# Head grouping and PSUM placement in the prompt attention of layer 1

A Trainium2 kernel in Tile, reviewed for correctness before it was run.

## The reference

~~~python
import jax, jax.numpy as jnp
from jax import lax
import numpy as np
D_MODEL = 1024
BATCH = 1
SEQ = 128
DEPTH = 2
DEC_BATCH = 1
DEC_SEQ = 256
PAST_LEN = 128
GRID_W = 64
N_EVEN = (DEPTH + 1) // 2
N_ODD = DEPTH // 2
H_A = 4
DK_A = 128
DV_A = 128
H_B = 4
DK_B = 128
DV_B = 128
SHORT_CONV = 5
C_CONV = H_B * (2 * DK_B + DV_B)
CHUNK = 32
H_C = 16
HD_C = 64
KH_MAX = 8
KW = 16
QBW = 16
KBW = QBW + KW
Q_BLOCK = 128
D_FF = 4 * D_MODEL
EPS = 1e-6
NEG_INF = -1e30
_AB_SIZES = (H_A * DK_A, H_A * DK_A, H_A * DK_A, H_A * DV_A, H_A * DV_A,
             C_CONV, H_B * DV_B, H_B, H_B, H_B, H_B)
D_IN_AB = 3 * H_A * DK_A + 2 * H_A * DV_A + C_CONV + H_B * DV_B + 4 * H_B
D_MIX_AB = H_A * DV_A + H_B * DV_B
kernel_name = 'hybrid_hgrn2_gdn_natten_prefix_dit'
def _split(x, sizes):
    offs, acc = [], 0
    for s in sizes[:-1]:
        acc += s
        offs.append(acc)
    return jnp.split(x, offs, axis=-1)
def _rmsnorm(x, g):
    x32 = x.astype(jnp.float32)
    y = x32 * lax.rsqrt(jnp.mean(x32 * x32, axis=-1, keepdims=True) + EPS)
    return (y * g.astype(jnp.float32)).astype(x.dtype)
def _l2norm(x):
    return x * lax.rsqrt(jnp.sum(x * x, axis=-1, keepdims=True) + EPS)
def _heads(x, h):
    b, t, _ = x.shape
    return x.reshape(b, t, h, -1).transpose(0, 2, 1, 3)
def _merge(x):
    b, h, t, d = x.shape
    return x.transpose(0, 2, 1, 3).reshape(b, t, h * d)
def _modulation(cond, w, b):
    m = jax.nn.silu(cond) @ w + b
    return jnp.split(m[:, None, :], 6, axis=-1)
def _short_conv(x, w):
    return lax.conv_general_dilated(
        x, w.astype(x.dtype), window_strides=(1,),
        padding=[(SHORT_CONV // 2, SHORT_CONV // 2)],
        dimension_numbers=('NWC', 'WIO', 'NWC'), feature_group_count=x.shape[-1])
def _gla_chunked(q, k, v, log_f, s0):
    b, h, t, _ = q.shape
    n = t // CHUNK
    rs = lambda a: a.reshape(b, h, n, CHUNK, a.shape[-1])
    q, k, v, log_f = rs(q), rs(k), rs(v), rs(log_f)
    g = jnp.cumsum(log_f, axis=3)
    tri = jnp.tril(jnp.ones((CHUNK, CHUNK), bool))[:, :, None]
    diff = g[:, :, :, :, None, :] - g[:, :, :, None, :, :]
    decay = jnp.where(tri, jnp.exp(jnp.where(tri, diff, 0.0)), 0.0)
    attn = jnp.einsum('bhntd,bhnsd,bhntsd->bhnts', q, k, decay)
    o_intra = jnp.einsum('bhnts,bhnsv->bhntv', attn, v)
    g_last = g[:, :, :, -1:, :]
    u = jnp.einsum('bhnsd,bhnsv->bhndv', k * jnp.exp(g_last - g), v)
    a_chunk = jnp.exp(g_last[:, :, :, 0])
    def step(s, inp):
        a_n, u_n = inp
        return a_n[..., None] * s + u_n, s
    s_final, s_before = lax.scan(step, s0, (jnp.moveaxis(a_chunk, 2, 0), jnp.moveaxis(u, 2, 0)))
    s_before = jnp.moveaxis(s_before, 0, 2)
    o_inter = jnp.einsum('bhntd,bhndv->bhntv', q * jnp.exp(g), s_before)
    return (o_intra + o_inter).reshape(b, h, t, -1), s_final
def _gated_delta_chunked(q, k, v, glog, beta, s0):
    b, h, t, _ = q.shape
    n = t // CHUNK
    rs = lambda a: a.reshape(b, h, n, CHUNK, a.shape[-1])
    q, k, v = rs(q), rs(k), rs(v)
    g = jnp.cumsum(glog.reshape(b, h, n, CHUNK), axis=-1)
    beta = beta.reshape(b, h, n, CHUNK)
    tri = jnp.tril(jnp.ones((CHUNK, CHUNK), bool))
    strict = jnp.tril(jnp.ones((CHUNK, CHUNK), bool), -1)
    diff = g[..., :, None] - g[..., None, :]
    L = jnp.where(tri, jnp.exp(jnp.where(tri, diff, 0.0)), 0.0)
    kb = k * beta[..., None]
    A = jnp.where(strict, jnp.einsum('bhntd,bhnsd->bhnts', kb, k) * L, 0.0)
    T = jnp.eye(CHUNK, dtype=A.dtype) + A
    u = lax.linalg.triangular_solve(T, v * beta[..., None], left_side=True, lower=True, unit_diagonal=True)
    w = lax.linalg.triangular_solve(T, kb * jnp.exp(g)[..., None], left_side=True, lower=True, unit_diagonal=True)
    attn = jnp.where(tri, jnp.einsum('bhntd,bhnsd->bhnts', q, k) * L, 0.0)
    qg = q * jnp.exp(g)[..., None]
    g_last = g[..., -1]
    kdec = k * jnp.exp(g_last[..., None] - g)[..., None]
    def step(s, inp):
        u_n, w_n, attn_n, qg_n, kdec_n, gl_n = inp
        v_new = u_n - jnp.einsum('bhtd,bhdv->bhtv', w_n, s)
        o_n = jnp.einsum('bhtd,bhdv->bhtv', qg_n, s) + jnp.einsum('bhts,bhsv->bhtv', attn_n, v_new)
        s = jnp.exp(gl_n)[..., None, None] * s + jnp.einsum('bhsd,bhsv->bhdv', kdec_n, v_new)
        return s, o_n
    xs = tuple(jnp.moveaxis(a, 2, 0) for a in (u, w, attn, qg, kdec, g_last))
    s_final, o = lax.scan(step, s0, xs)
    return jnp.moveaxis(o, 0, 2).reshape(b, h, t, -1), s_final
def _mixer_ab(h, w_in, w_out, lb, conv_w, a_log, dt_bias, gn_a, gn_b, s_hgrn, s_gdn):
    f32 = jnp.float32
    q_a, f_fw, f_bw, i_a, g_a, qkv_b, g_b, a_fw, a_bw, b_fw, b_bw = _split(h @ w_in, _AB_SIZES)
    lbh = lb.reshape(H_A, 1, DK_A)
    qa = _heads(jax.nn.silu(q_a), H_A).astype(f32) * DK_A ** -0.5
    va = _heads(i_a, H_A).astype(f32)
    s_h = s_hgrn.astype(f32)
    def hgrn_dir(f_raw, s0, flip):
        f = lbh + (1.0 - lbh) * jax.nn.sigmoid(_heads(f_raw, H_A).astype(f32))
        args = [qa, 1.0 - f, va, jnp.log(f)]
        if flip:
            args = [jnp.flip(a, axis=2) for a in args]
        o, s = _gla_chunked(*args, s0)
        return (jnp.flip(o, axis=2) if flip else o), s
    oa_f, sa_f = hgrn_dir(f_fw, s_h[:, 0], False)
    oa_b, sa_b = hgrn_dir(f_bw, s_h[:, 1], True)
    o_a = _rmsnorm(oa_f + oa_b, gn_a) * jax.nn.silu(_heads(g_a, H_A).astype(f32))
    qkv = jax.nn.silu(_short_conv(qkv_b, conv_w))
    q_b, k_b, v_b = _split(qkv, (H_B * DK_B, H_B * DK_B, H_B * DV_B))
    qb = _l2norm(_heads(q_b, H_B).astype(f32)) * DK_B ** -0.5
    kb = _l2norm(_heads(k_b, H_B).astype(f32))
    vb = _heads(v_b, H_B).astype(f32)
    s_g = s_gdn.astype(f32)
    def gdn_dir(a_raw, b_raw, d, s0, flip):
        beta = jax.nn.sigmoid(b_raw.astype(f32)).transpose(0, 2, 1)
        glog = (-jnp.exp(a_log[d].astype(f32))
                * jax.nn.softplus(a_raw.astype(f32) + dt_bias[d].astype(f32))).transpose(0, 2, 1)
        args = [qb, kb, vb, glog, beta]
        if flip:
            args = [jnp.flip(a, axis=2) for a in args]
        o, s = _gated_delta_chunked(*args, s0)
        return (jnp.flip(o, axis=2) if flip else o), s
    ob_f, sb_f = gdn_dir(a_fw, b_fw, 0, s_g[:, 0], False)
    ob_b, sb_b = gdn_dir(a_bw, b_bw, 1, s_g[:, 1], True)
    o_b = _rmsnorm(ob_f + ob_b, gn_b) * jax.nn.silu(_heads(g_b, H_B).astype(f32))
    o = jnp.concatenate([_merge(o_a), _merge(o_b)], axis=-1).astype(h.dtype)
    return (o @ w_out,
            jnp.stack([sa_f, sa_b], axis=1).astype(h.dtype),
            jnp.stack([sb_f, sb_b], axis=1).astype(h.dtype))
def _na_qkv(h, w_qkv, qn, kn):
    q, k, v = jnp.split(h @ w_qkv, 3, axis=-1)
    return _rmsnorm(_heads(q, H_C), qn), _rmsnorm(_heads(k, H_C), kn), _heads(v, H_C)
def _ctx_attention(q, k, v):
    b, h, t, d = q.shape
    qb = jnp.moveaxis(q.reshape(b, h, t // Q_BLOCK, Q_BLOCK, d), 2, 0)
    def blk(qi):
        s = jnp.einsum('bhqd,bhkd->bhqk', qi, k).astype(jnp.float32) * HD_C ** -0.5
        p = jax.nn.softmax(s, axis=-1)
        return jnp.einsum('bhqk,bhkd->bhqd', p.astype(v.dtype), v)
    o = lax.map(blk, qb)
    return jnp.moveaxis(o, 0, 2).reshape(b, h, t, d)
def _na_latent(q, k, v, k_ctx, v_ctx, rpb):
    b, h, t, d = q.shape
    rows = t // GRID_W
    kh = min(KH_MAX, rows)
    ncb = GRID_W // QBW
    qg = q.reshape(b, h, rows, GRID_W, d)
    kg = k.reshape(b, h, rows, GRID_W, d)
    vg = v.reshape(b, h, rows, GRID_W, d)
    qc = np.arange(GRID_W).reshape(ncb, QBW)
    kc0 = np.clip(np.arange(ncb) * QBW - KW // 2, 0, GRID_W - KBW)
    kcols = kc0[:, None] + np.arange(KBW)
    cstart = np.clip(qc - KW // 2, 0, GRID_W - KW)
    col_valid = (kcols[:, None, :] >= cstart[..., None]) & (kcols[:, None, :] < cstart[..., None] + KW)
    col_idx = np.clip(kcols[:, None, :] - qc[:, :, None] + KW - 1, 0, 2 * KW - 2)
    rpb_c = rpb.astype(jnp.float32)[:, :, col_idx]
    scale = HD_C ** -0.5
    def row_block(r):
        rs = jnp.clip(r - kh // 2, 0, rows - kh)
        q_r = lax.dynamic_index_in_dim(qg, r, axis=2, keepdims=False).reshape(b, h, ncb, QBW, d)
        k_r = lax.dynamic_slice_in_dim(kg, rs, kh, axis=2)[:, :, :, kcols]
        v_r = lax.dynamic_slice_in_dim(vg, rs, kh, axis=2)[:, :, :, kcols]
        s_win = jnp.einsum('bhjqd,bhajkd->bhjqak', q_r, k_r).astype(jnp.float32) * scale
        dr_idx = rs + jnp.arange(kh) - r + (KH_MAX - 1)
        bias = jnp.transpose(rpb_c[:, dr_idx], (0, 2, 3, 1, 4))
        s_win = jnp.where(col_valid[:, :, None, :], s_win + bias, NEG_INF).reshape(b, h, ncb, QBW, kh * KBW)
        s_ctx = jnp.einsum('bhjqd,bhld->bhjql', q_r, k_ctx).astype(jnp.float32) * scale
        p = jax.nn.softmax(jnp.concatenate([s_win, s_ctx], axis=-1), axis=-1)
        p_win = p[..., :kh * KBW].reshape(b, h, ncb, QBW, kh, KBW).astype(v.dtype)
        p_ctx = p[..., kh * KBW:].astype(v.dtype)
        o = (jnp.einsum('bhjqak,bhajkd->bhjqd', p_win, v_r)
             + jnp.einsum('bhjql,bhld->bhjqd', p_ctx, v_ctx.astype(v.dtype)))
        return o.reshape(b, h, GRID_W, d)
    o = lax.map(row_block, jnp.arange(rows))
    return jnp.moveaxis(o, 0, 2).reshape(b, h, t, d)
def _mlp(h, w1, w2):
    return jnp.square(jax.nn.relu(h @ w1)) @ w2
def setup_inputs(seed: int = 0) -> dict:
    key = jax.random.key(seed)
    ks = jax.random.split(key, 32)
    nrm = lambda k, shape, s: jax.random.normal(k, shape, jnp.float32) * s
    d = D_MODEL
    return {
        'x_prompt': nrm(ks[0], (BATCH, SEQ, d), 1.0),
        'x_sample': nrm(ks[1], (DEC_BATCH, DEC_SEQ, d), 1.0),
        'state_hgrn': nrm(ks[2], (DEC_BATCH, N_EVEN, 2, H_A, DK_A, DV_A), 0.5),
        'state_gdn': nrm(ks[3], (DEC_BATCH, N_EVEN, 2, H_B, DK_B, DV_B), 0.1),
        'cache_na_k': nrm(ks[4], (DEC_BATCH, N_ODD, H_C, PAST_LEN, HD_C), 1.0),
        'cache_na_v': nrm(ks[5], (DEC_BATCH, N_ODD, H_C, PAST_LEN, HD_C), 1.0),
        'c': nrm(ks[6], (DEC_BATCH, d), 1.0),
        'c_ctx': nrm(ks[7], (d,), 1.0),
        'ada_w': nrm(ks[8], (DEPTH, d, 6 * d), 0.5 * d ** -0.5),
        'ada_b': nrm(ks[9], (DEPTH, 6 * d), 0.02),
        'norm_g': 1.0 + nrm(ks[10], (DEPTH, 2, d), 0.01),
        'w_in_ab': nrm(ks[11], (N_EVEN, d, D_IN_AB), d ** -0.5),
        'w_out_ab': nrm(ks[12], (N_EVEN, D_MIX_AB, d), D_MIX_AB ** -0.5),
        'hgrn_lb': nrm(ks[13], (DEPTH + 1, H_A * DK_A), 0.1),
        'gdn_conv': nrm(ks[14], (N_EVEN, SHORT_CONV, 1, C_CONV), SHORT_CONV ** -0.5),
        'gdn_a_log': jnp.log(jax.random.uniform(ks[15], (N_EVEN, 2, H_B), jnp.float32, 1.0, 8.0)),
        'gdn_dt_bias': nrm(ks[16], (N_EVEN, 2, H_B), 0.1),
        'gn_hgrn': 1.0 + nrm(ks[17], (N_EVEN, DV_A), 0.01),
        'gn_gdn': 1.0 + nrm(ks[18], (N_EVEN, DV_B), 0.01),
        'w_qkv_na': nrm(ks[19], (N_ODD, d, 3 * H_C * HD_C), d ** -0.5),
        'qn_na': 1.0 + nrm(ks[20], (N_ODD, HD_C), 0.01),
        'kn_na': 1.0 + nrm(ks[21], (N_ODD, HD_C), 0.01),
        'rpb_na': nrm(ks[22], (N_ODD, H_C, 2 * KH_MAX - 1, 2 * KW - 1), 0.02),
        'w_out_na': nrm(ks[23], (N_ODD, H_C * HD_C, d), (H_C * HD_C) ** -0.5),
        'w_mlp1': nrm(ks[24], (DEPTH, d, D_FF), d ** -0.5),
        'w_mlp2': nrm(ks[25], (DEPTH, D_FF, d), D_FF ** -0.5),
    }
def reference(x_prompt, x_sample, state_hgrn, state_gdn, cache_na_k, cache_na_v, c,
              c_ctx, ada_w, ada_b, norm_g, w_in_ab, w_out_ab, hgrn_lb, gdn_conv,
              gdn_a_log, gdn_dt_bias, gn_hgrn, gn_gdn, w_qkv_na, qn_na, kn_na, rpb_na,
              w_out_na, w_mlp1, w_mlp2):
    xp, xs = x_prompt, x_sample
    bp = xp.shape[0]
    lbs = jnp.cumsum(jax.nn.softmax(hgrn_lb.astype(jnp.float32), axis=0), axis=0)
    new_hgrn, new_gdn, new_k, new_v = [], [], [], []
    for l in range(DEPTH):
        p_sh1, p_sc1, p_g1, p_sh2, p_sc2, p_g2 = _modulation(c_ctx[None, :], ada_w[l], ada_b[l])
        s_sh1, s_sc1, s_g1, s_sh2, s_sc2, s_g2 = _modulation(c, ada_w[l], ada_b[l])
        hp = _rmsnorm(xp, norm_g[l, 0]) * (1.0 + p_sc1) + p_sh1
        hs = _rmsnorm(xs, norm_g[l, 0]) * (1.0 + s_sc1) + s_sh1
        if l % 2 == 0:
            e = l // 2
            w = (w_in_ab[e], w_out_ab[e], lbs[l], gdn_conv[e], gdn_a_log[e], gdn_dt_bias[e], gn_hgrn[e], gn_gdn[e])
            zh = jnp.zeros((bp, 2, H_A, DK_A, DV_A), jnp.float32)
            zg = jnp.zeros((bp, 2, H_B, DK_B, DV_B), jnp.float32)
            mp, sh_new, sg_new = _mixer_ab(hp, *w, zh, zg)
            ms, _, _ = _mixer_ab(hs, *w, state_hgrn[:, e], state_gdn[:, e])
            new_hgrn.append(sh_new)
            new_gdn.append(sg_new)
        else:
            o = l // 2
            qp, kp, vp = _na_qkv(hp, w_qkv_na[o], qn_na[o], kn_na[o])
            mp = _merge(_ctx_attention(qp, kp, vp)) @ w_out_na[o]
            qs, ks_, vs = _na_qkv(hs, w_qkv_na[o], qn_na[o], kn_na[o])
            ms = _merge(_na_latent(qs, ks_, vs, cache_na_k[:, o], cache_na_v[:, o], rpb_na[o])) @ w_out_na[o]
            new_k.append(kp)
            new_v.append(vp)
        xp = xp + p_g1 * mp
        xs = xs + s_g1 * ms
        hp = _rmsnorm(xp, norm_g[l, 1]) * (1.0 + p_sc2) + p_sh2
        hs = _rmsnorm(xs, norm_g[l, 1]) * (1.0 + s_sc2) + s_sh2
        xp = xp + p_g2 * _mlp(hp, w_mlp1[l], w_mlp2[l])
        xs = xs + s_g2 * _mlp(hs, w_mlp1[l], w_mlp2[l])
    return (xp, xs, jnp.stack(new_hgrn, axis=1), jnp.stack(new_gdn, axis=1),
            jnp.stack(new_k, axis=1), jnp.stack(new_v, axis=1))
_first_inputs = setup_inputs
def setup_inputs(seed=0):
    import zlib
    import numpy as np
    out = dict(_first_inputs(seed))
    spreads = {}
    factors = {'state_hgrn': 24.002,
     'state_gdn': 25.308,
     'cache_na_k': 12.851,
     'norm_g': 3.763,
     'gn_hgrn': 38.355,
     'gn_gdn': 41.341,
     'qn_na': 57.726,
     'kn_na': 51.749,
     'rpb_na': 64.0,
     'cache_na_v': 8.0,
     'gdn_dt_bias': 2.739}
    for name, (base, spread) in spreads.items():
        noise = np.random.default_rng([zlib.crc32(name.encode()), seed]).standard_normal(out[name].shape)
        drawn = base * np.exp(spread * noise) if base else spread * noise
        out[name] = __import__('jax').numpy.asarray(drawn.astype(out[name].dtype))
    for name, factor in factors.items():
        out[name] = (out[name] * factor).astype(out[name].dtype)
    return out
_narrow_inputs = setup_inputs
def setup_inputs(seed=0):
    out = dict(_narrow_inputs(seed))
    wider = {'cache_na_k': 12.0,
     'norm_g': 3.55,
     'gn_hgrn': 7.98,
     'gn_gdn': 7.73,
     'qn_na': 11.44,
     'kn_na': 8.15,
     'rpb_na': 12.0}
    for name, times in wider.items():
        mean = out[name].mean()
        out[name] = (mean + times * (out[name] - mean)).astype(out[name].dtype)
    return out
_drawn_inputs = setup_inputs
def setup_inputs(seed=0):
    import zlib
    import numpy as np
    out = dict(_drawn_inputs(seed))
    spreads = {}
    factors = {}
    for name, (base, spread) in spreads.items():
        noise = np.random.default_rng([zlib.crc32(name.encode()), seed]).standard_normal(out[name].shape)
        drawn = base * np.exp(spread * noise) if base else spread * noise
        out[name] = __import__('jax').numpy.asarray(drawn.astype(out[name].dtype))
    for name, factor in factors.items():
        out[name] = (out[name] * factor).astype(out[name].dtype)
    return out
~~~

## The kernel before

This version failed with a data race:

~~~text
PsumBankConflict: PSUM bank conflict (core 0): PE WRITE(acc_1328_6786) and the earlier PE WRITE(acc_1328_6786) both use PSUM bank 4, partitions 0-31, and nothing orders them: the earlier instruction is PE instruction #3662 and engine PE is only synchronized with PE instructions through #3607. PSUM collision: two Tensor Engine matmuls from different row tiles (stationary operands at SBUF partitions 0 and 64, tiling mode 64x128) write the same PSUM bank quadrant (partitions 0-127 and 0-127) without ordering. The PE array runs different row tiles of one tiling mode concurrently; on trn2 this is NRT error 1004 (PSUM_COLLISION) at 4 or more fp32 columns per matmul and silently wrong sums at 1-2 columns. Order the two with a semaphore wait, or put them on different banks. (neuron-cc's scheduler fences such pairs, in a pass concourse does not run; Tile serializes the accesses to each PSUM bank.)
Prior Instruction I-6787 :  PE Matmult out=[dt.float32@acc_1328_6786_set:[[512, 128], [1, 128]]] in=[dt.float32@m4_1169_5952_set:[[1024, 64], [1, 128]], dt.float32@m12_1167_5950_set:[[3072, 64], [1, 128]]] start_tensor_calc=True stop_tensor_calc=True tile_size=(64, 128) tile_position=(0, 0) 
[cut]
~~~

Parts that the change does not touch are left out, as marked.

~~~python
from contextlib import ExitStack
import numpy as np
import concourse.bass as bass
import concourse.tile as tile
from concourse import mybir
from concourse._compat import with_exitstack
F32 = mybir.dt.float32
F32R = mybir.dt.float32r
U32 = mybir.dt.uint32
AF = mybir.ActivationFunctionType
ALU = mybir.AluOpType
AX = mybir.AxisListType
PSUM = bass.MemoryType.PSUM
DRAM = bass.MemoryType.DRAM
P = 128
D = 1024
KT = 8
NT = 3
T = NT * P
DFF = 4096
EPS = 1e-6
NEG = -1e30
GW = 64
KW = 16
NH = 16
HD = 64
LEVELS = (1, 2, 4, 8, 16, 32, 64)
CONST_NAMES = ["ident", "ones", "le", "ge", "lt", "gt"]
CONST_NAMES += [f"m{L}" for L in LEVELS] + ["sel", "cmask"]
def make_consts():
# ... lines 31 to 49 left out
    m["cmask"] = np.where((b < GW) & ((b < c0) | (b >= c0 + KW)), NEG, 0.0)
    return np.ascontiguousarray(np.stack([m[n].astype(np.float32) for n in CONST_NAMES], axis=1))
class Trunk:
    def __init__(self, ctx, tc, ins, outs, dbg=None):
# ... lines 54 to 58 left out
        self.cp = ec(tc.tile_pool(name="cp", bufs=1))
        self.wp = ec(tc.tile_pool(name="wp", bufs=1))
        self.sp = ec(tc.tile_pool(name="sp", bufs=1))
        self.dp = ec(tc.tile_pool(name="dp", bufs=1, space=DRAM))
        self.pp = ec(tc.tile_pool(name="pp", bufs=1, space=PSUM))
# ... lines 64 to 72 left out
    def sb(self, shape, tag, bufs, dt=F32):
        return self.sp.tile(shape, dt, tag=tag, bufs=bufs, name=self.uid(tag))
# ... lines 75 to 82 left out
    def const(self, shape, name, dt=F32):
        return self.cp.tile(shape, dt, tag=name, name=name)
    def ps(self, shape, tag, bufs):
        return self.pp.tile(shape, F32, tag=tag, bufs=bufs, name=self.uid(tag))
# ... lines 87 to 89 left out
    def slab(self, src, a, b):
        raws = []
        for g in range(2):
            raw = self.wp.tile([P, a // 2, b], F32, tag="raw", bufs=5, name=self.uid("raw"))
# ... lines 94 to 96 left out
    def split_w(self, raws, a, b):
        nc = self.nc
        his, los = [], []
        for raw in raws:
            hi = self.wp.tile([P, a // 2, b], F32R, tag="whi", bufs=3, name=self.uid("whi"))
            lo = self.wp.tile([P, a // 2, b], F32R, tag="wlo", bufs=3, name=self.uid("wlo"))
# ... lines 103 to 107 left out
    def start(self):
# ... lines 109 to 154 left out
        self.lb1 = self.const([P, 4], "lb1")
        nc.vector.tensor_scalar(self.lb1, self.lb, -1.0, 1.0, op0=ALU.mult, op1=ALU.add)
    def ada_block(self, l, nb):
        nc, i = self.nc, self.i
# ... lines 159 to 171 left out
    def ada_fm(self, l, j):
        nc = self.nc
        A = self.const([P, 2, KT], f"A{l}{j}")
        B = self.const([P, 2, KT], f"B{l}{j}")
        g = self.prm[:, 16 + (l * 2 + j) * KT:16 + (l * 2 + j + 1) * KT]
        for kind in range(2):
            for half in range(2):
                mrow = self.ada_block(l, (3 * j + kind) * 2 + half)
                pt = self.ps([P, 4, 2], "tmp", 2)
                for q in range(4):
                    nc.tensor.transpose(pt[:, q, :], mrow[:, q * P:(q + 1) * P], self.c["ident"][0:2, 0:2])
                dst = (B if kind == 0 else A)[:, :, half * 4:half * 4 + 4]
                src = pt.rearrange("p q v -> p v q")
                if kind == 0:
                    nc.vector.tensor_copy(dst, src)
                else:
                    nc.vector.scalar_tensor_tensor(
                        dst, src, 1.0, g[:, half * 4:half * 4 + 4].unsqueeze(1).broadcast_to([P, 2, 4]),
                        op0=ALU.add, op1=ALU.mult)
        return A, B
    def ada_gate_rows(self, l, j):
        nc = self.nc
        scr = self.dp.tile([2, D], F32, tag=f"gs{l}{j}", name=f"gs{l}{j}")
        for half in range(2):
            mrow = self.ada_block(l, (3 * j + 2) * 2 + half)
            nc.scalar.dma_start(scr[:, half * 512:(half + 1) * 512], mrow)
        return scr
    def spread_gate(self, scr):
# ... lines 200 to 273 left out
    def evac_f(self, d, h):
        nc = self.nc
        def f(pg):
            s = self.sb([P, NT, P], "hf", 2)
            nc.scalar.activation(s, pg.rearrange("p (t c) -> p t c", t=NT), AF.Sigmoid)
            nc.vector.tensor_scalar(self.G[:, d, :, h], s, self.lb1[:, h:h + 1], self.lb[:, h:h + 1],
                                    op0=ALU.mult, op1=ALU.add)
        return f
    @staticmethod
# ... lines 283 to 288 left out
    def hgrn_tile(self, t):
        nc = self.nc
        q = self.qa[:, t].rearrange("p h c -> p (h c)")
        Q = self.m4([P, 2, 512])
        K = self.m4([P, 2, 512])
        G = self.G[:, :, t].rearrange("p d h c -> p d (h c)")
        nc.vector.tensor_scalar(K, G, -1.0, 1.0, op0=ALU.mult, op1=ALU.add)
        AT = self.g2([P, 4, P])
        ks = self.g2([P, 512])
        nc.gpsimd.tensor_tensor(ks, K[:, 0], K[:, 1], op=ALU.add)
        pd = self.ps([P, 4, P], "acc", 6)
        for h in range(4):
            c = slice(h * P, (h + 1) * P)
            nc.tensor.matmul(pd[:, h], ks[:, c], q[:, c], start=True, stop=True)
        nc.vector.tensor_mul(AT, pd, self.c["ident"].unsqueeze(1).broadcast_to([P, 4, P]))
        nc.vector.tensor_mul(Q[:, 0], q, G[:, 1])
        nc.vector.tensor_mul(Q[:, 1], q, G[:, 0])
        tot, nt = G, 512
        for L in LEVELS:
            km = self.g2([P, 512])
            nc.scalar.activation(km.rearrange("p (b two l) -> p b two l", two=2, l=L), self.mixed(K, L, False), AF.Copy)
            pm = self.ps([P, 4, P], "acc", 6)
            for h in range(4):
                c = slice(h * P, (h + 1) * P)
                nc.tensor.matmul(pm[:, h], km[:, c], self.mixed(Q[:, :, c], L, False),
                                 start=True, stop=True)
            nc.vector.copy_predicated(AT, self.c[f"m{L}"].bitcast(U32).unsqueeze(1).broadcast_to([P, 4, P]), pm)
            tk = self.mixed(tot, 1, True)
            nb = nt // 2
            bc = lambda ap: ap.broadcast_to([P, nb, 2, L])
# ... lines 319 to 324 left out
            new = self.g2([P, 2, 256])[:, :, :nb]
            pr = tot.rearrange("p d (b two) -> p d b two", two=2)
            nc.vector.tensor_mul(new, pr[:, :, :, 0], pr[:, :, :, 1])
            tot, nt = new, nb
        return AT, Q, K, tot
    def hgrn(self):
# ... lines 331 to 336 left out
        for t in (0, 1, 2):
            AT, Q, K, tot = self.hgrn_tile(t)
            res[t] = (AT, Q, tot)
            for d in range(2):
# ... lines 341 to 348 left out
                for h in range(4):
                    nc.tensor.matmul(pu[:, h], kt[:, h], v[:, t, h * P:(h + 1) * P], start=True, stop=True)
                S = self.g2([P, 4, P])
                if t == 0:
                    nc.vector.tensor_copy(S, pu)
                    nc.sync.dma_start(self.o["state_hgrn"][0, 0, d].rearrange("h k v -> k h v"), S)
                else:
                    for h in range(4):
                        nc.vector.scalar_tensor_tensor(S[:, h], S0[:, d, h], tot[:, d, h:h + 1], pu[:, h],
                                                       op0=ALU.mult, op1=ALU.add)
                    u[d] = S
            if t == 1:
# ... lines 361 to 366 left out
    def hgrn_out(self, t, r, Sf, Sb):
        nc = self.nc
        AT, Q, _ = r
        po = self.ps([P, 4, P], "acc", 6)
        for h in range(4):
            c = slice(h * P, (h + 1) * P)
            nc.tensor.matmul(po[:, h], self.va[:, t, c], AT[:, h], start=True, stop=(Sf is None))
            if Sf is not None:
                nc.tensor.matmul(po[:, h], Sf[:, h], Q[:, 1, c], start=False, stop=False)
                nc.tensor.matmul(po[:, h], Sb[:, h], Q[:, 0, c], start=False, stop=True)
        nc.scalar.activation(self.oT[:, 0:4, t * P:(t + 1) * P], po, AF.Copy)
    def gdn_tiles(self):
        nc, i = self.nc, self.i
# ... lines 380 to 389 left out
    def gates(self, src, hh):
# ... lines 391 to 422 left out
        for dst, m0, m1 in ((self.eg, "le", "ge"), (self.egd, "gt", "lt"), (self.egl, "ones", "ones")):
            pe = self.ps([P, NT, 8], "tmp", 2)
            for d, m in ((0, m0), (1, m1)):
                nc.tensor.matmul(pe[:, :, d * 4:d * 4 + 4], self.c[m], self.glog[:, :, d * 4:d * 4 + 4], start=True, stop=True)
            nc.scalar.activation(dst, pe, AF.Exp)
    def evac_conv(self, n):
        nc = self.nc
        kind, h = n // 4, n % 4
        def f(pg):
# ... lines 432 to 437 left out
            for j in range(1, 5):
                nc.vector.scalar_tensor_tensor(acc, raw[:, j:j + 386], w(j), acc, op0=ALU.mult, op1=ALU.add)
            sg = self.g2([P, 386])
            nc.scalar.activation(sg, acc, AF.Sigmoid)
            if kind < 2:
                dst = self.kq[:, :, h, 1 - kind, :]
            else:
                dst = self.g2([P, NT, P])
            two = lambda x: x[:, 130:386].rearrange("p (t c) -> p t c", t=2)
            nc.gpsimd.tensor_tensor(dst[:, 0], acc[:, :P], sg[:, :P], op=ALU.mult)
            nc.gpsimd.tensor_tensor(dst[:, 1:3], two(acc), two(sg), op=ALU.mult)
            if kind == 0:
                return
# ... lines 451 to 474 left out
    def gdn_prep(self):
# ... lines 476 to 481 left out
        for t in range(NT):
            pk = []
            for j in range(2):
                p = self.ps([P, 2, 2, P], "acc", 6)
                for h in range(2):
                    nc.tensor.matmul(p[:, h], self.kq[:, t, 2 * j + h, 0], self.kq[:, t, 2 * j + h], start=True, stop=True)
                pk.append(p)
            for d in range(2):
                tri, strict = (("le", "gt"), ("ge", "lt"))[d]
                G = self.g2([P, 4, P])
                nc.gpsimd.tensor_tensor(G, b4(self.c[tri]), self.glog[:, t, d * 4:d * 4 + 4].unsqueeze(2).broadcast_to([P, 4, P]),
                                        op=ALU.mult)
                pd = self.ps([P, 4, P], "acc", 6)
                nc.tensor.matmul(pd, self.c[strict], G, start=True, stop=True)
                L = self.g2([P, 4, P])
                nc.scalar.activation(L, pd, AF.Exp)
# ... lines 498 to 505 left out
                if t:
                    pe = self.ps([P, 4, P], "acc", 6)
                    nc.tensor.matmul(pe, self.c["ones"], G, start=True, stop=True)
                    eb = self.g2([P, 4, P])
                    nc.scalar.activation(eb, pe, AF.Exp)
# ... lines 511 to 513 left out
    def gdn_solve(self):
        nc = self.nc
        NC = self.NC
# ... lines 517 to 523 left out
        s1 = self.dp.tile([P, 2, 384], F32, tag="s1", name="s1")
        s2 = self.dp.tile([P, 2, 384], F32, tag="s2", name="s2")
        nc.sync.dma_start(s1[:, 0], N2[:, 0].rearrange("p t h c -> p (t h c)"))
        nc.sync.dma_start(s1[:, 1], N3)
        A = self.m4([96, 32, 32])
# ... lines 529 to 531 left out
        X = self.m4([96, 32, 32])
# ... lines 533 to 543 left out
        XC = self.sb([P, 2, NT, 4, 32], "nc", 2)
        nc.sync.dma_start(f(XC), s2.rearrange("p d c -> p (d c)"))
        XD = self.sb([P, 2, NT, 4, 32], "nc", 2)
# ... lines 547 to 551 left out
    def gdn_levels(self, t, d):
        nc = self.nc
        b4 = lambda x: x.unsqueeze(1).broadcast_to([P, 4, P])
        X = self.g2([P, 4, P])
        XT = self.XT[:, t, d]
# ... lines 557 to 561 left out
        N = self.NT_[:, t, d]
        cd = self.cd[:, t, d].unsqueeze(2).broadcast_to([P, 4, P])
        for L in (32, 64):
            B = self.g2([P, 4, P])
            nc.gpsimd.tensor_tensor(B, N, b4(self.c[f"m{L}"]), op=ALU.mult)
            pp = self.ps([P, 4, P], "acc", 6)
            for h in range(4):
                nc.tensor.matmul(pp[:, h], B[:, h], X[:, h], start=True, stop=True)
            pb = self.g2([P, 4, P])
            nc.vector.tensor_mul(pb, pp, cd)
            pt = self.ps([P, 4, P], "acc", 6)
            for h in range(4):
                nc.tensor.matmul(pt[:, h], pb[:, h], XT[:, h], start=True, stop=True)
            if L == 32:
                px = self.ps([P, 4, P], "acc", 6)
                for h in range(4):
                    nc.tensor.matmul(px[:, h], XT[:, h], pb[:, h], start=True, stop=True)
                nc.vector.tensor_sub(X, X, px)
            nc.vector.tensor_sub(XT, XT, pt)
    def gdn_step(self, t, d, S, want):
        nc = self.nc
        bc = lambda x: x.unsqueeze(2).broadcast_to([P, 4, P])
        R = self.g2([P, 4, P])
        nc.gpsimd.tensor_tensor(R, self.vt[:, t], bc(self.cv[:, t, d]), op=ALU.mult)
        if S is not None:
            pk = self.ps([P, 4, P], "acc", 6)
            for h in range(4):
                nc.tensor.matmul(pk[:, h], self.kq[:, t, h, 0], S[:, h], start=True, stop=True)
            ks = self.g2([P, 4, P])
            nc.vector.tensor_mul(ks, pk, bc(self.cs[:, t, d]))
            nc.vector.tensor_sub(R, R, ks)
        pw = self.ps([P, 4, P], "acc", 6)
        for h in range(4):
            nc.tensor.matmul(pw[:, h], self.XT[:, t, d, h], R[:, h], start=True, stop=True)
        w = self.g2([P, 4, P])
        nc.scalar.activation(w, pw, AF.Copy)
# ... lines 598 to 602 left out
        for h in range(4):
            nc.tensor.matmul(pu[:, h], self.kt[:, t, h], ws[:, h], start=True, stop=True)
        S2 = self.g2([P, 4, P])
        if S is None:
            nc.vector.tensor_copy(S2, pu)
        else:
            for h in range(4):
                nc.vector.scalar_tensor_tensor(S2[:, h], S[:, h], self.egl[:, t, d * 4 + h:d * 4 + h + 1], pu[:, h],
                                               op0=ALU.mult, op1=ALU.add)
        return w, S2
    def gdn_out(self, t, w, S):
        nc = self.nc
        po = self.ps([P, 4, P], "acc", 6)
        for h in range(4):
            for d in range(2):
                last = d == 1 and S is None
                nc.tensor.matmul(po[:, h], w[d][:, h], self.AT_[:, t, d, h], start=(d == 0), stop=last)
            if S is not None:
                for d in range(2):
                    nc.tensor.matmul(po[:, h], S[d][:, h], self.qg[t, d][:, h], start=False, stop=(d == 1))
        nc.scalar.activation(self.oT[:, 4:8, t * P:(t + 1) * P], po, AF.Copy)
    def gdn(self):
        nc, i = self.nc, self.i
# ... lines 626 to 632 left out
        w, S = {}, {}
        w[1, 0], S[0] = self.gdn_step(1, 0, S0[:, 0], True)
        w[2, 1], S[1] = self.gdn_step(2, 1, S0[:, 1], True)
        w[2, 0], _ = self.gdn_step(2, 0, S[0], False)
        w[1, 1], _ = self.gdn_step(1, 1, S[1], False)
        self.gdn_out(1, (w[1, 0], w[1, 1]), (S0[:, 0], S[1]))
        self.gdn_out(2, (w[2, 0], w[2, 1]), (S[0], S0[:, 1]))
        for d in range(2):
            w[0, d], Sp = self.gdn_step(0, d, None, True)
            nc.sync.dma_start(self.o["state_gdn"][0, 0, d].rearrange("h k v -> k h v"), Sp)
        self.gdn_out(0, (w[0, 0], w[0, 1]), None)
# ... lines 644 to 650 left out
    def mix_out(self):
# ... lines 652 to 662 left out
                continue
            q2 = self.g2([P, NT, P])
            q = self.kq[:, :, h, 1]
            nc.gpsimd.tensor_tensor(q2, q, q, op=ALU.mult)
            nc.tensor.matmul(st, sel[:, 64 + (h + 4) * 8:64 + (h + 4) * 8 + 8], q2.rearrange("p t c -> p (t c)"),
                             start=False, stop=False)
        rr = self.g2([8, T])
        nc.scalar.activation(rr, st, AF.Sqrt, bias=e8)
        nc.vector.reciprocal(rr, rr)
        yhi, ylo = self.m12([P, KT, T], F32R), self.m12([P, KT, T], F32R)
        for h in range(8):
            pb = self.ps([P, T], "acc", 6)
            nc.tensor.matmul(pb, self.c["ident"][0:8, h:h + 1].broadcast_to([8, P]), rr, start=True, stop=True)
            nc.gpsimd.tensor_tensor(self.oT[:, h], self.oT[:, h], self.sg[:, h], op=ALU.mult)
            y = self.g2([P, T])
            nc.vector.tensor_mul(y, self.oT[:, h], pb)
            nc.scalar.activation(yhi[:, h], y, AF.Copy)
            nc.vector.tensor_sub(ylo[:, h], y, yhi[:, h].bitcast(F32))
        return yhi, ylo
    def residual(self, g, t, c, ps):
        nc = self.nc
        tmp = self.g2([P, 512])
        nc.vector.tensor_mul(tmp, ps, g[0 if t == 0 else 1][:, c])
        nc.vector.tensor_add(self.x[:, t, c], self.x[:, t, c], tmp)
    def proj_residual(self, w, hh, scr):
        g = self.spread_gate(scr)
        for b in range(2):
            c = slice(b * 512, (b + 1) * 512)
            self.tm_block(w[:, c], hh, lambda t, pg: self.residual(g, t, c, pg))
    def mlp(self, l, hh, scr):
        nc, i = self.nc, self.i
        hhi, hlo = hh
        acc = [[self.ps([P, 512], "acc", 6) for _ in range(2)] for _ in range(NT)]
        g = self.spread_gate(scr)
        NB = DFF // 256
        for b in range(NB):
            raw = self.slab(i["w_mlp1"][l, :, b * 256:(b + 1) * 256].rearrange("(k p) n -> p k n", p=P), KT, 256)
            w1hi, w1lo = self.split_w(raw, KT, 256)
            raw = self.slab(i["w_mlp2"][l, b * 256:(b + 1) * 256, :].rearrange("(f p) n -> p f n", p=P), 2, D)
            w2hi, w2lo = self.split_w(raw, 2, D)
            for n in range(2):
                pg = self.ps([P, T], "tmp", 2)
                c = slice(n * P, (n + 1) * P)
                for k in range(KT):
                    nc.tensor.matmul(pg, w1hi(k)[:, c], hhi[:, k], start=(k == 0), stop=False)
                    nc.tensor.matmul(pg, w1hi(k)[:, c], hlo[:, k], start=False, stop=False)
                    nc.tensor.matmul(pg, w1lo(k)[:, c], hhi[:, k], start=False, stop=(k == KT - 1))
                r = self.g2([P, T])
                nc.scalar.activation(r, pg, AF.Relu)
                s = self.g2([P, T])
                nc.gpsimd.tensor_tensor(s, r, r, op=ALU.mult)
                shi, slo = self.g2([P, T], F32R), self.g2([P, T], F32R)
                nc.scalar.activation(shi, s, AF.Copy)
                nc.vector.tensor_sub(slo, s, shi.bitcast(F32))
                first, last = b == 0 and n == 0, b == NB - 1 and n == 1
                for t in range(NT):
                    tc_ = slice(t * P, (t + 1) * P)
                    for c2 in range(2):
                        o = slice(c2 * 512, (c2 + 1) * 512)
                        nc.tensor.matmul(acc[t][c2], shi[:, tc_], w2hi(n)[:, o], start=first, stop=False)
                        nc.tensor.matmul(acc[t][c2], shi[:, tc_], w2lo(n)[:, o], start=False, stop=False)
                        nc.tensor.matmul(acc[t][c2], slo[:, tc_], w2hi(n)[:, o], start=False, stop=last)
        for t in range(NT):
            for c2 in range(2):
                self.residual(g, t, slice(c2 * 512, (c2 + 1) * 512), acc[t][c2])
    def layer0(self):
        nc, i = self.nc, self.i
        W = i["w_in_ab"][0]
        hh = self.norm(*self.ada_fm(0, 0))
        self.hgrn_tiles()
        self.gdn_tiles()
        self.gates(W[:, 4608:4624], hh)
        for b in range(2):
            self.fm_block(W[:, b * 256:b * 256 + 256], hh, lambda n, pg: self.evac_q(b * 2 + n)(pg))
            for d in range(2):
                o = 512 * (1 + d) + b * 256
                self.fm_block(W[:, o:o + 256], hh, lambda n, pg: self.evac_f(d, b * 2 + n)(pg))
        self.tm_block(W[:, 1536:2048], hh, lambda t, pg: nc.scalar.activation(self.va[:, t], pg, AF.Copy))
        for b in range(6):
            o = 2560 + b * 256
            self.fm_block(W[:, o:o + 256], hh, lambda n, pg: self.evac_conv(b * 2 + n)(pg))
        self.sg = self.m12([P, 8, T])
        for b in range(4):
            o = (2048, 2304, 4096, 4352)[b]
            self.fm_block(W[:, o:o + 256], hh, lambda n, pg: self.evac_gate(b * 2 + n)(pg))
        self.oT = self.m12([P, 8, T])
        self.hgrn()
        self.gdn()
        scr = self.ada_gate_rows(0, 0)
        m2 = self.ada_fm(0, 1)
        scr2 = self.ada_gate_rows(0, 1)
        self.next = (self.ada_fm(1, 0), self.ada_gate_rows(1, 0), self.ada_fm(1, 1), self.ada_gate_rows(1, 1))
        yy = self.mix_out()
        self.load_x()
        self.proj_residual(i["w_out_ab"][0], yy, scr)
        self.dump("x0", self.x)
        hh = self.norm(*m2)
        self.mlp(0, hh, scr2)
        self.dump("x1", self.x)
    @staticmethod
    def flip64(ap):
        (ps, np_), (st, n) = ap.ap
        return bass.AP(tensor=ap.tensor, offset=ap.offset + 63 * st, ap=[[ps, np_], [64 * st, n // 64], [-st, 64]])
    def na_bias_rows(self):
        nc, i = self.nc, self.i
        scr = self.dp.tile([NH * 15, P], F32, tag="rpb", name="rpb")
        rp = self.g2([120, 2, P])
        nc.gpsimd.memset(rp, 0.0)
        nc.sync.dma_start(rp[:, :, 48:79], i["rpb_na"][0].rearrange("h (a b) c -> (h a b) c", a=15, b=1)
                          .rearrange("(r two) c -> r two c", two=2))
        nc.sync.dma_start(scr.rearrange("(r two) c -> r two c", two=2), rp)
        self.rpb = scr
    def na_bias(self, qt, hg):
        nc = self.nc
        b = self.m6([P, 4, 384])
        scr = self.rpb
        for rl in range(2):
            for kr in range(4):
                dr = kr - (2 * qt + rl) + 7
                src = bass.AP(tensor=scr.tensor, offset=scr.offset + (hg * 4 * 15 + dr) * P,
                              ap=[[1, 64], [15 * P, 4], [1, 64]])
                nc.sync.dma_start(b[rl * 64:rl * 64 + 64, :, kr * 64:kr * 64 + 64], src)
        nc.gpsimd.memset(b[:, :, 256:384], 0.0)
        v = b[:, :, 0:256].rearrange("p h (r c) -> p h r c", r=4)
        m = self.c["cmask"][:, 0:64].unsqueeze(1).unsqueeze(1).broadcast_to([P, 4, 4, 64])
        nc.gpsimd.tensor_tensor(v, v, m, op=ALU.add)
        return b
    def evac_qk(self, kind, b, outs):
        nc = self.nc
        def f(t, pg):
            sq = self.g2([P, 8, HD])
            pv = pg.rearrange("p (h c) -> p h c", h=8)
            nc.scalar.activation(sq, pv, AF.Square)
            ss = self.sb([P, 8], "ss8", 4)
            nc.vector.tensor_reduce(ss, sq, axis=AX.X, op=ALU.add)
            nc.scalar.activation(ss, ss, AF.Sqrt, scale=1.0 / HD, bias=self.eps[:, 0:1])
            nc.vector.reciprocal(ss, ss)
            o = self.g2([P, 8, HD])
            nc.vector.tensor_mul(o, pv, ss.unsqueeze(2).broadcast_to([P, 8, HD]))
            outs.append(o)
            if kind == 1 and t == 0:
                ko = self.g2([P, 8, HD])
                nc.gpsimd.tensor_tensor(ko, o, self.knb.unsqueeze(1).broadcast_to([P, 8, HD]), op=ALU.mult)
                nc.sync.dma_start(self.o["cache_na_k"][0, 0, b * 8:b * 8 + 8].rearrange("h s d -> s h d"), ko)
        return f
    def attn_qkv(self, hh):
        nc, i = self.nc, self.i
        W = i["w_qkv_na"][0]
        self.qT = self.m12([P, KT, T])
        self.kall = self.m12([P, KT, 384])
        self.kp = self.m4([P, KT, P])
        self.v = self.m12([P, NT, D])
        self.vc = self.m4([P, NH, HD])
        nc.sync.dma_start(self.vc, i["cache_na_v"][0, 0].rearrange("h s d -> s h d"))
        kc = self.m4([P, NH, HD])
        nc.sync.dma_start(kc, i["cache_na_k"][0, 0].rearrange("h s d -> s h d"))
        for k in range(KT):
            pt = self.ps([P, P], "tmp", 2)
            nc.tensor.transpose(pt, kc[:, 2 * k:2 * k + 2].rearrange("p h d -> p (h d)"), self.c["ident"])
            nc.scalar.activation(self.kall[:, k, 256:384], pt, AF.Copy)
        qs = self.const([P, 1], "qs")
        nc.vector.tensor_scalar(qs, self.prm[:, 62:63], HD ** -0.5, None, op0=ALU.mult)
        ksc = self.prm[:, 63:64]
        for kind in range(2):
            for b in range(2):
                o = kind * D + b * 512
                tm = []
                self.tm_block(W[:, o:o + 512], hh, self.evac_qk(kind, b, tm))
                for k in range(4):
                    pt = self.ps([P, T], "tmp", 2)
                    for t in range(NT):
                        nc.tensor.transpose(pt[:, t * P:(t + 1) * P], tm[t][:, 2 * k:2 * k + 2].rearrange("p h d -> p (h d)"),
                                            self.c["ident"])
                    kt = b * 4 + k
                    if kind == 0:
                        nc.vector.tensor_scalar(self.qT[:, kt, :P], pt[:, :P], qs, None, op0=ALU.mult)
                        dst = self.qT[:, kt, P:].rearrange("p (r c) -> p r c", c=64)
                        nc.vector.tensor_scalar(dst, self.flip64(pt[:, P:]), qs, None, op0=ALU.mult)
                    else:
                        nc.scalar.activation(self.kp[:, kt], pt[:, :P], AF.Copy, scale=ksc)
                        nc.scalar.activation(self.kall[:, kt, 0:256], pt[:, P:], AF.Copy, scale=ksc)
        for b in range(2):
            c = slice(b * 512, (b + 1) * 512)
            self.tm_block(W[:, 2 * D + b * 512:2 * D + b * 512 + 512], hh,
                          lambda t, pg: nc.scalar.activation(self.v[:, t, c], pg, AF.Copy))
        nc.sync.dma_start(self.o["cache_na_v"][0, 0].rearrange("h s d -> s h d"),
                          self.v[:, 0].rearrange("p (h d) -> p h d", h=NH))
    def attn_finish(self, po, ssum, ot, half):
        nc = self.nc
        r = self.sb([P, 8], "ss8", 4)
        nc.vector.reciprocal(r, ssum)
        nc.vector.tensor_mul(ot[:, half * 512:half * 512 + 512].rearrange("p (h d) -> p h d", h=8), po,
                             r.unsqueeze(2).broadcast_to([P, 8, HD]))
    def attn_prompt(self):
        nc = self.nc
        ot = self.m4([P, D])
        for half in range(2):
            po = self.ps([P, 8, HD], "acc", 6)
            sm = self.sb([P, 8], "ss8", 4)
            for hg in range(2):
                h0 = half * 8 + hg * 4
                ps = self.ps([P, 4, P], "acc", 6)
                for j in range(4):
                    h = h0 + j
                    r = slice((h % 2) * 64, (h % 2) * 64 + 64)
                    nc.tensor.matmul(ps[:, j], self.qT[r, h // 2, :P], self.kp[r, h // 2], start=True, stop=True)
                mx = self.sb([P, 4], "mx", 4)
                nc.vector.tensor_reduce(mx, ps, axis=AX.X, op=ALU.max)
                p = self.g2([P, 4, P])
                nc.vector.tensor_tensor(p, ps, mx.unsqueeze(2).broadcast_to([P, 4, P]), op=ALU.subtract)
                nc.scalar.activation(p, p, AF.Exp)
                nc.vector.tensor_reduce(sm[:, hg * 4:hg * 4 + 4], p, axis=AX.X, op=ALU.add)
                pt = self.ps([P, 4, P], "tmp", 2)
                for j in range(4):
                    nc.tensor.transpose(pt[:, j], p[:, j], self.c["ident"])
                pT = self.g2([P, 4, P])
                nc.scalar.activation(pT, pt, AF.Copy)
                for j in range(4):
                    h = h0 + j
                    nc.tensor.matmul(po[:, hg * 4 + j], pT[:, j], self.v[:, 0, h * HD:h * HD + HD], start=True, stop=True)
            self.attn_finish(po, sm, ot, half)
        return ot
    def attn_sample(self, qt):
        nc = self.nc
        ot = self.m4([P, D])
        for half in range(2):
            po = self.ps([P, 8, HD], "acc", 6)
            sm = self.sb([P, 8], "ss8", 4)
            for hg in range(2):
                bias = self.na_bias(qt, half * 2 + hg)
                mx = self.sb([P, 4], "mx", 4)
                ss = []
                for j in range(4):
                    h = half * 8 + hg * 4 + j
                    r = slice((h % 2) * 64, (h % 2) * 64 + 64)
                    ps = self.ps([P, 384], "acc", 6)
                    nc.tensor.matmul(ps, self.qT[r, h // 2, P + qt * P:2 * P + qt * P], self.kall[r, h // 2], start=True, stop=True)
                    s = self.g2([P, 384])
                    nc.vector.tensor_tensor_reduce(s, ps, bias[:, j], scale=1.0, scalar=-3.0e38, op0=ALU.add, op1=ALU.max,
                                                   accum_out=mx[:, j:j + 1])
                    ss.append(s)
                nc.vector.tensor_scalar(mx, mx, -1.0, None, op0=ALU.mult)
                for j in range(4):
                    h = half * 8 + hg * 4 + j
                    s = ss[j]
                    nc.scalar.activation(s, s, AF.Exp, bias=mx[:, j:j + 1], accum_out=sm[:, hg * 4 + j:hg * 4 + j + 1])
                    pt = self.ps([P, 3, P], "tmp", 2)
                    for k in range(3):
                        nc.tensor.transpose(pt[:, k], s[:, k * P:(k + 1) * P], self.c["ident"])
                    pT = self.g2([P, 3, P])
                    nc.scalar.activation(pT, pt, AF.Copy)
                    vv = (self.v[:, 1, h * HD:h * HD + HD], self.v[:, 2, h * HD:h * HD + HD], self.vc[:, h])
                    for k in range(3):
                        nc.tensor.matmul(po[:, hg * 4 + j], pT[:, k], vv[k], start=(k == 0), stop=(k == 2))
            self.attn_finish(po, sm, ot, half)
        return ot
    def layer1(self):
        nc, i = self.nc, self.i
        m1, scr1, m2, scr2 = self.next
        self.knb = self.const([P, HD], "knb")
        nc.scalar.dma_start(self.knb, i["kn_na"].broadcast_to([P, HD]))
        self.na_bias_rows()
        hh = self.norm(*m1)
        self.attn_qkv(hh)
        ot = [self.attn_prompt(), self.attn_sample(0), self.attn_sample(1)]
        yhi, ylo = self.m12([P, KT, T], F32R), self.m12([P, KT, T], F32R)
        for k in range(KT):
            pt = self.ps([P, T], "tmp", 2)
            for t in range(NT):
                nc.tensor.transpose(pt[:, t * P:(t + 1) * P], ot[t][:, k * P:(k + 1) * P], self.c["ident"])
            y = self.g2([P, T])
            nc.scalar.activation(y[:, :P], pt[:, :P], AF.Copy)
            nc.scalar.activation(y[:, P:].rearrange("p (r c) -> p r c", c=64), self.flip64(pt[:, P:]), AF.Copy)
            nc.scalar.activation(yhi[:, k], y, AF.Copy)
            nc.vector.tensor_sub(ylo[:, k], y, yhi[:, k].bitcast(F32))
        self.proj_residual(i["w_out_na"][0], (yhi, ylo), scr1)
        self.dump("x2", self.x)
        hh = self.norm(*m2)
        self.mlp(1, hh, scr2)
        nc.sync.dma_start(self.o["y_prompt"][0], self.x[:, 0])
        nc.sync.dma_start(self.o["y_sample"][0].rearrange("(t p) d -> p t d", p=P), self.x[:, 1:3])
INS = ["x_prompt", "x_sample", "state_hgrn", "state_gdn", "cache_na_k", "cache_na_v", "c", "c_ctx", "ada_w", "ada_b",
       "norm_g", "w_in_ab", "w_out_ab", "hgrn_lb", "gdn_conv", "gdn_a_log", "gdn_dt_bias", "gn_hgrn", "gn_gdn",
       "w_qkv_na", "qn_na", "kn_na", "rpb_na", "w_out_na", "w_mlp1", "w_mlp2"]
OUTS = [("y_prompt", (1, 128, D)), ("y_sample", (1, 256, D)), ("state_hgrn", (1, 1, 2, 4, P, P)),
        ("state_gdn", (1, 1, 2, 4, P, P)), ("cache_na_k", (1, 1, NH, P, HD)), ("cache_na_v", (1, 1, NH, P, HD))]
@with_exitstack
def trunk_kernel(ctx, tc, ins, outs):
    t = Trunk(ctx, tc, ins, outs)
    t.start()
    t.layer0()
    t.layer1()
def kernel(**inputs):
    import concourse.bacc as bacc
    from concourse.bass_utils import run_bass_kernel_spmd
    nc = bacc.Bacc("TRN2", target_bir_lowering=False, num_devices=1)
    arrays, ins, outs = {}, {}, {}
    for name in INS + ["consts"]:
        a = make_consts() if name == "consts" else np.ascontiguousarray(inputs[name])
        arrays[f"in_{name}"] = a
        ins[name] = nc.dram_tensor(f"in_{name}", a.shape, mybir.dt.from_np(a.dtype), kind="ExternalInput").ap()
    for name, shape in OUTS:
        outs[name] = nc.dram_tensor(f"out_{name}", shape, F32, kind="ExternalOutput").ap()
    with tile.TileContext(nc) as tc:
        trunk_kernel(tc, ins, outs)
    r = run_bass_kernel_spmd(nc, [arrays], core_ids=[0])
    return tuple(r.results[0][f"out_{name}"] for name, _ in OUTS)
~~~

## The change

The change regroups the heads that `attn_prompt` handles together, so that the four score matmuls sharing one PSUM tile all take their operands from the same 64 partitions. Each `hg` pass now covers the heads of one parity inside a half, and the two passes use separate score tiles. The softmax sums and the value products are written at each head's own place in the half, so `attn_finish` and the output layout stay as they were.

~~~diff
--- before.py
+++ after.py
@@ -859,28 +859,26 @@
         for half in range(2):
             po = self.ps([P, 8, HD], "acc", 6)
             sm = self.sb([P, 8], "ss8", 4)
             for hg in range(2):
-                h0 = half * 8 + hg * 4
+                heads = [half * 8 + 2 * j + hg for j in range(4)]
                 ps = self.ps([P, 4, P], "acc", 6)
-                for j in range(4):
-                    h = h0 + j
+                for j, h in enumerate(heads):
                     r = slice((h % 2) * 64, (h % 2) * 64 + 64)
                     nc.tensor.matmul(ps[:, j], self.qT[r, h // 2, :P], self.kp[r, h // 2], start=True, stop=True)
                 mx = self.sb([P, 4], "mx", 4)
                 nc.vector.tensor_reduce(mx, ps, axis=AX.X, op=ALU.max)
                 p = self.g2([P, 4, P])
                 nc.vector.tensor_tensor(p, ps, mx.unsqueeze(2).broadcast_to([P, 4, P]), op=ALU.subtract)
                 nc.scalar.activation(p, p, AF.Exp)
-                nc.vector.tensor_reduce(sm[:, hg * 4:hg * 4 + 4], p, axis=AX.X, op=ALU.add)
+                nc.vector.tensor_reduce(sm.rearrange("p (j two) -> p j two", two=2)[:, :, hg], p, axis=AX.X, op=ALU.add)
                 pt = self.ps([P, 4, P], "tmp", 2)
                 for j in range(4):
                     nc.tensor.transpose(pt[:, j], p[:, j], self.c["ident"])
                 pT = self.g2([P, 4, P])
                 nc.scalar.activation(pT, pt, AF.Copy)
-                for j in range(4):
-                    h = h0 + j
-                    nc.tensor.matmul(po[:, hg * 4 + j], pT[:, j], self.v[:, 0, h * HD:h * HD + HD], start=True, stop=True)
+                for j, h in enumerate(heads):
+                    nc.tensor.matmul(po[:, h - half * 8], pT[:, j], self.v[:, 0, h * HD:h * HD + HD], start=True, stop=True)
             self.attn_finish(po, sm, ot, half)
         return ot
     def attn_sample(self, qt):
         nc = self.nc
~~~

## The check

The check is the build for the chip, then a run in the instruction-level simulator with its race detector on. The run must end, and the outputs must be finite and agree with the reference within bounds. The ways it can end:

A. it passes
B. a data race: two accesses to the same memory (SBUF, PSUM or DRAM) that nothing orders, a PSUM bank conflict among them
C. a semaphore race: a wait that different increments can meet, or an increment or clear that is not ordered with a wait and can change what the wait sees
D. deadlock or hang: instructions wait on each other for ever, whether the build finds the cycle, the simulator stops, or the run times out
E. NaN or inf turns up in an output or on the way
F. wrong values: finite, but they differ from the reference by more than the check allows
G. a read of memory that was never written or still holds another tile's data, or an access out of bounds
H. the build refuses the kernel: no space, an operand or instruction that the hardware rules do not allow, or a check of the builder such as low-precision accumulation
I. the chip stops the program with an error

## The review, before the run

**Score tile `ps`, the reported conflict.** The old heads `h0 + j` alternated parity, so `r` alternated between partitions 0–63 and 64–127 inside one bank. Now `heads = [half * 8 + 2 * j + hg for j in range(4)]`.
- For half 0, hg 0 the heads are 0, 2, 4, 6, all with `r` = 0:64. For hg 1 they are 1, 3, 5, 7, all with `r` = 64:128. Half 1 adds 8 and keeps the parity.
- Each bank therefore receives one row tile per tile lifetime. The tiles of the two passes are separate `acc` allocations.

**Reuse of an `acc` slot by the other row tile.** A later `ps` may land on a bank last written from the other parity. The old tile is read on VectorE by `tensor_reduce` and `tensor_tensor`, and its slot is released after those reads. The new writer on TensorE waits for VectorE, which had waited for the old matmuls, so the two writes are ordered. A former `po` is ordered in the same way through `attn_finish`.

**`po`.** The operands are `pT[:, j]` and `self.v[:, 0, ...]`, 128 partitions each, so there is no row tiling. Column `h - half * 8` equals 2j + hg: 0, 2, 4, 6 and then 1, 3, 5, 7, each of the eight written once. Every group is a single matmul with `start=True, stop=True`. The PSUM page of the Trainium skill says that such a start clears status bits over the bank and leaves the data, so finished columns survive.

**`sm`.** The view `"p (j two) -> p j two"` indexed by `hg` is a [128, 4] output with step 2, the same shape as before. Element 2j + hg matches the `po` column. Both passes together fill all eight elements before `nc.vector.reciprocal(r, ssum)`, so there is no unwritten read.

**Operand indexing.** `h // 2` is half*4 + j. `attn_qkv` stores heads 2k and 2k+1 of block b in `kt = b * 4 + k`, so query, key and parity agree. The value slice uses the real `h`.

**Other matmuls with 64 contraction rows.** `attn_sample` still alternates parity, but each head gets its own `ps = self.ps([P, 384], "acc", 6)`. That is 1536 bytes, padded to one bank, with one matmul in it. Neighbouring heads write different banks, and reuse passes through the VectorE `tensor_tensor_reduce`. The output projection and the MLP use full 128-row contractions, and their forms already ran in layer 0 ahead of the reported failure.

**Capacity and deadlock.** Six `acc` banks and two `tmp` banks make eight, as before. The number and order of allocations in `attn_prompt` do not change.

**Code that ran only partly before.**
- `na_bias` reads row h*15 + dr with dr from 4 to 10. The largest element is 235*128 + 126, inside 240*128.
- With partition p holding query column 63 − p, the bias index c + p − 48 equals key column − query column + 15, which matches the reference.
- With four grid rows the window start is always 0, so using all 256 local keys under a column mask is right.
- The sample path keeps `hg * 4 + j` for both `sm` and `po`, consistent with its own contiguous heads.

**Numerics.** Each prompt row still subtracts its own maximum, and the sums are positive. Masked sample entries go through Exp at about −1e30 and become 0, with no NaN. Scores reach thousands under the widened inputs, so a near tie between keys could amplify upstream error. The hi/lo products guard the large projections against that.

**Least trusted place.** This is the sample attention and final output, whose values the earlier abort left unchecked, together with the omitted helpers. The regrouping itself closes consistently.

A 0.76, B 0.07, C 0.01, D 0.02, E 0.01, F 0.09, G 0.02, H 0.01, I 0.01

Forecast: A

## The result

The version passed the check.

## Why

**Where the earlier run failed.** The tool text names `acc_1328_6786`, with an output row of 512 elements of which one matmul writes 128. One operand is an `m4` tensor with row 1024, the other an `m12` tensor with row 3072. That fits `self.kp` (`[P, KT, P]`) and `self.qT` (`[P, KT, T]`) writing a `ps[:, j]` in `attn_prompt`. In `attn_sample` both operands are `m12` tiles with row 3072, so the report does not come from there.

The old loop used `h = h0 + j` with `r = slice((h % 2) * 64, ...)`. Four consecutive heads therefore alternated between partitions 0–63 and 64–127 while writing one bank. No engine reads the tile between those writes, so no wait separated them.

**Why the score tile now holds.** `heads = [half * 8 + 2 * j + hg for j in range(4)]` gives 0, 2, 4, 6, then 1, 3, 5, 7, and 8 more for the second half. Within one `ps` the parity is always `hg`, so all four matmuls use one row tile. The other parity has its own `ps`. A `[P, 4, P]` fp32 tile is 2048 bytes, exactly one bank, so the two passes cannot share a bank while both tiles live.

**Reuse of a bank.** `attn_prompt` takes six `acc` tiles in all: a `po` and two `ps` per half, against `bufs` of 6. Later tiles, among them the per-head `ps` of `attn_sample`, come back to used banks. A `ps` is read on VectorE by `tensor_reduce` and `tensor_tensor` before its slot is free, and a `po` by `attn_finish`. A new TensorE writer thus waits for VectorE, which had waited for the old matmuls.

**Why the numbers stay right.** Two other places had to move with the heads.
- The sum goes to `sm.rearrange("p (j two) -> p j two", two=2)[:, :, hg]`, element 2j + hg.
- The product goes to `po[:, h - half * 8]`, which is also 2j + hg. `attn_finish` divides `po` by `ssum` element by element and relies on this agreement.

Keeping `sm[:, hg * 4:hg * 4 + 4]` would have divided most heads by another head's sum, giving finite wrong values. Keeping `po[:, hg * 4 + j]` as well would have made the sums agree again but stored heads in parity order, so `ot` would no longer match the rows of `w_out_na`. Neither variant was run.

Eight separate `start=True, stop=True` matmuls share the `po` bank. Each accumulation group is one matmul, so a later start clears no partial sum still being added to. Here the operands span 128 partitions, so there are no row tiles to collide.

**The sample path.** It keeps alternating parity, but each head has its own `ps = self.ps([P, 384], "acc", 6)`, one matmul per tile. Four such score rows of 1536 bytes would not fit one 2048-byte bank in any case.

**What is not settled.** The earlier run stopped inside the prompt attention, and this run passed as a whole. Together they show that the regrouping removed the conflict and that the rest of layer 1 is within bounds. They do not show the numerical margin, which slots Tile chose, or which waits the build emitted.

## On a chip

No run on a chip is shown. The PSUM page of the Trainium skill says that two row tiles of one tiling mode that write one bank quadrant at the same time end in error 1004 at four or more fp32 columns per matmul, or in silently wrong sums at 1–2 columns; the simulator's detector found no such pair left. Nothing shown settles whether the chip's activation tables for `AF.Exp` and `AF.Sqrt` keep the outputs within the same bounds.

## The review in hindsight

The forecast was right. The deciding step was listing the heads of each pass (0, 2, 4, 6 and 1, 3, 5, 7) and then checking that "Element 2j + hg matches the `po` column". The first closes the bank conflict; the second closes the wrong-value risk that a regrouping brings.

The review also turned to `attn_sample`, which still alternates parity, and found one matmul per bank there.

One step was thinner than it could have been. The review took it for granted that the reported conflict lay in `attn_prompt`. The rows of 1024 and 3072 elements in the tool text, matched with `self.kp` and `self.qT`, would have shown it. The reuse argument needed no tile count: `attn_prompt` takes six `acc` tiles against six slots, but which slots Tile chose is not shown, so the argument has to hold for reuse inside the function as well as outside it.

## What to carry to other kernels

When several matmuls with 64 contraction rows write one PSUM bank, list the start partition of each stationary operand; different row tiles of one tiling mode that write one bank quadrant need an ordering wait or an explicit drain between them, or separate banks. When a fix regroups loop items, follow every index derived from the old grouping: operand slices, statistics and output columns must all move together. Look also for sibling loops with the same alternation, and check whether each of their tiles takes one row tile or several.
